# A change to a kernel

A Trainium2 kernel in raw Bass. Each change is traced through the code before it is run; then its result is given, and at the end why.

## The inputs

From the reference program:

~~~python
D_MODEL = 1024
BATCH = 1
SEQ = 256
DEPTH = 2
N_MIXERS = 2
N_A_LAYERS = (DEPTH + 1) // 2
N_B_LAYERS = DEPTH // 2
NORM_EPS = 1e-6
A_WIDTH = 2 * D_MODEL
A_GROUPS = 8
A_CHUNK = 128
A_GROUP_DIM = A_WIDTH // A_GROUPS
B_HEADS = 4
B_KEY_DIM = D_MODEL // 2
B_VAL_DIM = D_MODEL
B_HEAD_K = B_KEY_DIM // B_HEADS
B_HEAD_V = B_VAL_DIM // B_HEADS
B_GATE_RANK = 16
B_GATE_NORM = 16.0
B_CHUNK = 64
B_PROJ = 2 * B_KEY_DIM + 2 * B_VAL_DIM + B_GATE_RANK
P_HEADS = 8
P_NKEYS = 128
P_EXPERTS = P_NKEYS * P_NKEYS
P_QDIM = 256
P_HALF = P_QDIM // 2
P_TOPK = 16
P_BLOCK = 128
kernel_name = "hybrid_gmlp_gla_peer_trunk"
_drawn_inputs = setup_inputs
def setup_inputs(seed: int = 0) -> dict:
    key = jax.random.key(seed)
    ks = jax.random.split(key, 24)
    f32 = jnp.float32
    def nrm(k, shape, scale):
        return jax.random.normal(k, shape, f32) * scale
    return {
        "x": nrm(ks[0], (BATCH, SEQ, D_MODEL), 1.0),
        "norm_mix": 1.0 + nrm(ks[1], (DEPTH, D_MODEL), 0.02),
        "norm_ffn": 1.0 + nrm(ks[2], (DEPTH, D_MODEL), 0.02),
        "final_norm": 1.0 + nrm(ks[3], (D_MODEL,), 0.02),
        "a_w_in": nrm(ks[4], (N_A_LAYERS, D_MODEL, 2 * A_WIDTH), D_MODEL ** -0.5),
        "a_b_in": nrm(ks[5], (N_A_LAYERS, 2 * A_WIDTH), 0.02),
        "a_ln_g": 1.0 + nrm(ks[6], (N_A_LAYERS, A_WIDTH), 0.02),
        "a_ln_b": nrm(ks[7], (N_A_LAYERS, A_WIDTH), 0.02),
        "a_w_s": nrm(ks[8], (N_A_LAYERS, A_GROUPS, A_CHUNK, A_CHUNK), A_CHUNK ** -0.5),
        "a_b_s": 1.0 + nrm(ks[9], (N_A_LAYERS, A_GROUPS, A_CHUNK), 0.02),
        "a_w_out": nrm(ks[10], (N_A_LAYERS, A_WIDTH, D_MODEL), A_WIDTH ** -0.5),
        "b_w_in": nrm(ks[11], (N_B_LAYERS, D_MODEL, B_PROJ), D_MODEL ** -0.5),
        "b_w_g2": nrm(ks[12], (N_B_LAYERS, B_GATE_RANK, B_KEY_DIM), B_GATE_RANK ** -0.5),
        "b_b_g": nrm(ks[13], (N_B_LAYERS, B_KEY_DIM), 0.02),
        "b_norm": 1.0 + nrm(ks[14], (N_B_LAYERS, B_HEAD_V), 0.02),
        "b_w_out": nrm(ks[15], (N_B_LAYERS, B_VAL_DIM, D_MODEL), B_VAL_DIM ** -0.5),
        "p_w_q": nrm(ks[16], (DEPTH, D_MODEL, P_HEADS * P_QDIM), D_MODEL ** -0.5),
        "p_k1": nrm(ks[17], (DEPTH, P_NKEYS, P_HALF), P_HALF ** -0.5),
        "p_k2": nrm(ks[18], (DEPTH, P_NKEYS, P_HALF), P_HALF ** -0.5),
        "p_u": nrm(ks[19], (DEPTH, P_EXPERTS, D_MODEL), D_MODEL ** -0.5),
        "p_v": nrm(ks[20], (DEPTH, P_EXPERTS, D_MODEL), P_HEADS ** -0.5),
    }
def setup_inputs(seed=0):
    import zlib
    import numpy as np
    out = dict(_drawn_inputs(seed))
    spreads = {}
    factors = {'final_norm': 2.986, 'b_b_g': 6.669, 'b_norm': 3.887}
    for name, (base, spread) in spreads.items():
        noise = np.random.default_rng([zlib.crc32(name.encode()), seed]).standard_normal(out[name].shape)
        drawn = base * np.exp(spread * noise) if base else spread * noise
        out[name] = __import__('jax').numpy.asarray(drawn.astype(out[name].dtype))
    for name, factor in factors.items():
        out[name] = (out[name] * factor).astype(out[name].dtype)
    return out
~~~

## The kernel

This version passes the check below. Parts that the changes do not touch are left out, as marked.

~~~python
from contextlib import ExitStack
import numpy as np
import concourse.bass as bass
from concourse import mybir
F32 = mybir.dt.float32
F32R = mybir.dt.float32r
BF16 = mybir.dt.bfloat16
U32 = mybir.dt.uint32
ALU = mybir.AluOpType
ACT = mybir.ActivationFunctionType
AX = mybir.AxisListType
P = 128
D = 1024
KB = D // P
T = 256
TT = T // P
TILE = 1024
BANK = 512
EPS = 1e-6
A_WIDTH = 2048
A_GROUPS = 8
A_GDIM = A_WIDTH // A_GROUPS
A_BLOCKS = 2 * A_WIDTH // TILE
YB = A_WIDTH // P
B_HEADS = 4
B_HK = 128
B_HV = 256
B_KEY = B_HEADS * B_HK
B_RANK = 16
B_LEVELS = 7
P_HEADS = 8
P_ROWS = 2 * P_HEADS
NK = 128
TOPK = 16
PICKS = P_HEADS * TOPK
N_SMALL = 6
GROUP = 4
GROUPS = T // GROUP
TURN_AT = 88
N_LATE = 2 * GROUPS // 4
RAW_SLOTS = 4
SPLIT_SLOTS = 2
LOWEST = -3.0e38
N_AIN = A_BLOCKS * KB
N_AOUT = YB
N_WQ = P_ROWS
N_EXP = NK
N_BQK = 2 * B_KEY // P
N_BVR = 2 * KB
N_BOUT = KB
AIN = 0
AOUT = AIN + N_AIN
WQ = [AOUT + N_AOUT, 0]
UT = [WQ[0] + N_WQ, 0]
VT = [UT[0] + N_EXP, 0]
BQK = VT[0] + N_EXP
BVR = BQK + N_BQK
BOUT = BVR + N_BVR
WQ[1] = BOUT + N_BOUT
UT[1] = WQ[1] + N_WQ
VT[1] = UT[1] + N_EXP
TILES = VT[1] + N_EXP
def lo_count(n):
    return n + 1 - N_LATE * sum(n >= VT[l] for l in range(2))
def trunk(nc, t, out):
    with ExitStack() as ctx:
        def sb(name, shape, dt=F32):
            return ctx.enter_context(nc.sbuf_tensor(name, shape, dt))
        def sem(name):
            return ctx.enter_context(nc.semaphore(name))
        raw = [sb(f"raw{s}", [P, TILE]) for s in range(RAW_SLOTS)]
        tile_hi = [sb(f"tile_hi{s}", [P, TILE], F32R) for s in range(SPLIT_SLOTS)]
        tile_lo = [sb(f"tile_lo{s}", [P, TILE], F32R) for s in range(SPLIT_SLOTS)]
        hT_hi = sb("hT_hi", [P, KB, T], F32R)
        hT_lo = sb("hT_lo", [P, KB, T], F32R)
        x = sb("x", [P, TT, D])
        consts = sb("consts", [P, 3, P])
        ident, iota, tri16 = consts[:, 0, :], consts[:, 1, :], consts[:, 2, :]
        keysT = sb("keysT", [P, 2, 2, NK])
        gains = sb("gains", [P, 4, KB])
        b_sT = sb("b_sT", [P, A_GROUPS])
        picks = sb("picks", [P, TT, 3, PICKS])
        picksT = sb("picksT", [P, 3, T])
# ... lines 84 to 86 left out
        rstd = sb("rstd", [P, TT])
# ... lines 88 to 91 left out
        def overlay(parts):
            with ExitStack() as own:
                return [own.enter_context(nc.sbuf_tensor(*p)) for p in parts]
# ... lines 95 to 103 left out
            ("pos_af", [P, P_HEADS, TOPK], F32),
            ("pos_bf", [P, P_HEADS, TOPK], F32),
        ])
        sb("reserved_small", [P, 2048])
        equal2, gelu_out = overlay([("equal2", [P, 2, P, GROUP], BF16), ("gelu_out", [P, 2, T], F32)])
        w_hi0, w_hi1, w_lo0, w_lo1 = overlay([(f"w_{n}", [P, T], F32R) for n in ("hi0", "hi1", "lo0", "lo1")])
        w_hi, w_lo = [w_hi0, w_hi1], [w_lo0, w_lo1]
# ... lines 111 to 114 left out
        (_, qT, scores, cand, look) = overlay([
            ("pad_peer", [P, 80 * T], F32),
            ("qT", [P, P_ROWS, T], F32),
            ("scores", [P, TT, P_ROWS, NK], F32),
            ("cand", [P, P_HEADS, TOPK * TOPK], F32),
            ("look", [P, P_HEADS, TOPK, TOPK], F32),
        ])
        (b_in, ln_g, ln_b, zv, zu, wsT, yT_hi, yT_lo) = overlay([
            ("b_in", [P, 2 * A_WIDTH], F32),
            ("ln_g", [P, A_WIDTH], F32),
            ("ln_b", [P, A_WIDTH], F32),
            ("zv", [P, TT, A_WIDTH], F32),
            ("zu", [P, TT, A_WIDTH], F32),
            ("wsT", [P, A_GROUPS, P], F32),
            ("yT_hi", [P, YB, T], F32R),
            ("yT_lo", [P, YB, T], F32R),
        ])
        (gq, gk, gcum, z_la, z_tmp, ed0, ed1, qe0, qe1, ke0, ke1, score_in, score_x, bv, br, bsg, bo, bg_row,
         bnorm_row, w_g2, w_g, masks, g_lrT, head_ms) = overlay([
            ("gq", [P, B_HEADS, T], F32),
            ("gk", [P, B_HEADS, T], F32),
            ("gcum", [P, B_HEADS, T], F32),
# ... lines 137 to 151 left out
            ("bnorm_row", [P, B_HV], F32),
            ("w_g2", [B_RANK, B_KEY], F32),
            ("w_g", [P, KB, B_RANK], F32),
            ("masks", [P, B_LEVELS + 1, P], U32),
            ("g_lrT", [B_RANK, T], F32),
            ("head_ms", [P, 4, TT * B_HEADS], F32),
        ])
        ed, qe, ke = [ed0, ed1], [qe0, qe1], [ke0, ke1]
        (_, hn, hT) = overlay([("pad_norm", [P, 112 * T], F32), ("hn", [P, TT, D], F32), ("hT", [P, KB, T], F32)])
        (_, final_row) = overlay([("pad_final", [P, 104 * T], F32), ("final_row", [P, D], F32)])
        psum = ctx.enter_context(nc.psum_tensor("psum", [P, 8, BANK], F32))
        raw_loaded = [sem(f"raw_loaded{s}") for s in range(RAW_SLOTS)]
        hi_ready, lo_ready, tile_used = sem("hi_ready"), sem("lo_ready"), sem("tile_used")
        numbers_ready = sem("numbers_ready")
        consts_loaded = sem("consts_loaded")
        x_loaded, small_loaded, gla_loaded, final_loaded = sem("x_loaded"), sem("small_loaded"), sem("gla_loaded"), sem("final_loaded")
        ws_masked = sem("ws_masked")
        dve_chain, act_chain = sem("dve_chain"), sem("act_chain")
        x_ready = [sem(f"x_ready{i}") for i in range(5)]
        squares = [sem(f"squares{i}") for i in range(5)]
        ms_ready = [sem(f"ms_ready{i}") for i in range(5)]
        rms_ready = [sem(f"rms_ready{i}") for i in range(5)]
        hn_ready = [sem(f"hn_ready{i}") for i in range(5)]
        hn_turned = [sem(f"hn_turned{i}") for i in range(4)]
        hT_ready = [sem(f"hT_ready{i}") for i in range(4)]
        hT_hi_ready = [sem(f"hT_hi_ready{i}") for i in range(4)]
        hT_lo_ready = [sem(f"hT_lo_ready{i}") for i in range(4)]
        ain_biased, ain_gelu = sem("ain_biased"), sem("ain_gelu")
# ... lines 180 to 196 left out
        gmat_done = [sem(f"gmat_done{l}") for l in range(2)]
        gated = [sem(f"gated{l}") for l in range(2)]
        w_hi_ready = [sem(f"w_hi_ready{l}") for l in range(2)]
        w_lo_ready = [sem(f"w_lo_ready{l}") for l in range(2)]
        glr_done, glr_copied, la_done, z_ready, la_abs, la_exp, la_ln, la_ready = (
            sem("glr_done"), sem("glr_copied"), sem("la_done"), sem("z_ready"), sem("la_abs"), sem("la_exp"), sem("la_ln"), sem("la_ready"))
# ... lines 203 to 205 left out
        bv_copied, sig_done, silu_done, o_done, o_squares, o_ms, o_rms, o_ready, o_turned, oT_hi_ready, oT_lo_ready = (
            sem("bv_copied"), sem("sig_done"), sem("silu_done"), sem("o_done"), sem("o_squares"), sem("o_ms"), sem("o_rms"),
            sem("o_ready"), sem("o_turned"), sem("oT_hi_ready"), sem("oT_lo_ready"))
        normed_out, stored = sem("normed_out"), sem("stored")
        def bank_pair(b, n=2):
            return psum[:, b:b + n, :].rearrange("p b c -> p (b c)")
        block = ctx.enter_context(nc.Block())
        @block.sync
        def _(sp):
            sp.dma_start(x[:, :, :], t["x"].rearrange("(h p) d -> p h d", p=P)).then_inc(x_loaded, 16)
            sp.dma_start(consts[:, :, :], t["consts"]).then_inc(consts_loaded, 16)
            sp.dma_start(gains[:, :, :], t["gains"]).then_inc(consts_loaded, 16)
            def load(src, slot):
                sp.dma_start(raw[slot][:, :], src).then_inc(raw_loaded[slot], 16)
            def stage(name, first, start, end, made=lo_ready, offset=None):
                if offset is None:
                    offset = lo_count(first + start - RAW_SLOTS) - (start - RAW_SLOTS)
                with sp.Fori(start // RAW_SLOTS, end // RAW_SLOTS) as i:
                    for s in range(RAW_SLOTS):
                        sp.wait_ge(made, i * RAW_SLOTS + (offset + s - RAW_SLOTS))
                        load(t[name][i * RAW_SLOTS + s], s)
            for s in range(RAW_SLOTS):
                load(t["a_in"][s], s)
            stage("a_in", AIN, RAW_SLOTS, N_AIN)
            stage("a_out", AOUT, 0, N_AOUT)
            for l in range(2):
                stage(f"w_q{l}", WQ[l], 0, N_WQ)
                early = N_EXP - N_LATE
                stage(f"u{l}", UT[l], 0, early + RAW_SLOTS)
                stage(f"u{l}", UT[l], early + RAW_SLOTS, N_EXP, late_lo_ready[l], 1 - early)
                for s in range(RAW_SLOTS):
                    sp.wait_ge(late_lo_ready[l], N_LATE - RAW_SLOTS + s + 1)
                    load(t[f"v{l}"][s], s)
                stage(f"v{l}", VT[l], RAW_SLOTS, N_EXP)
                if l == 0:
                    stage("b_qk", BQK, 0, N_BQK)
                    stage("b_vr", BVR, 0, N_BVR)
                    stage("b_out", BOUT, 0, N_BOUT)
            for h in range(TT):
                sp.wait_ge(normed_out, h + 1)
                sp.dma_start(out[h], hn[:, h, :]).then_inc(stored, 16)
            sp.wait_ge(stored, 16 * TT)
        @block.gpsimd
        def _(pool):
            small = [(wsT[:, :, :], t["w_sT"]), (b_sT[:, :], t["b_sT"]),
                     (b_in[:, :], t["b_in"].partition_broadcast(P)),
                     (ln_g[:, :], t["ln_g"].partition_broadcast(P)), (ln_b[:, :], t["ln_b"].partition_broadcast(P)),
                     (keysT[:, :, :, :], t["keysT"])]
            for dst, src in small:
                pool.dma_start(dst, src).then_inc(small_loaded, 16)
            pool.wait_ge(small_loaded, 16 * N_SMALL)
            pool.affine_select(out=wsT[:, :, :], in_=wsT[:, :, :], compare_op=ALU.is_ge, fill=0.0, base=0,
                               pattern=[[0, A_GROUPS], [1, P]], channel_multiplier=-1).then_inc(ws_masked, 1)
            def late_experts(l):
                pool.wait_ge(shifted[l], TT)
                pool.memset(acts[:, N_EXP - N_LATE:N_EXP, :], 1.0).then_inc(ones_ready[l], 1)
                first = UT[l] + N_EXP - N_LATE
                with pool.Fori(0, N_LATE // RAW_SLOTS) as i:
                    for c in range(RAW_SLOTS):
                        pool.wait_ge(hi_ready, i * RAW_SLOTS + (first + c + 1))
                        pool.tensor_tensor(tile_lo[c % SPLIT_SLOTS][:, :], raw[c][:, :], tile_hi[c % SPLIT_SLOTS][:, :].bitcast(F32),
                                           ALU.subtract).then_inc(late_lo_ready[l], 1)
            late_experts(0)
            pool.wait_ge(x_ready[2], 4)
            gla = [(masks[:, :, :], t["masks"]), (w_g[:, :, :], t["w_g"]), (w_g2[:, :], t["w_g2"]),
                   (bg_row[:, :], t["b_g"].partition_broadcast(P)), (bnorm_row[:, :], t["b_norm"].partition_broadcast(P))]
            for dst, src in gla:
                pool.dma_start(dst, src).then_inc(gla_loaded, 16)
            pool.memset(score_in[:, :, :], 0.0).then_inc(score_zeroed, 1)
            late_experts(1)
            pool.wait_ge(x_ready[4], 4)
            pool.dma_start(final_row[:, :], t["final_norm"].partition_broadcast(P)).then_inc(final_loaded, 16)
        @block.scalar
        def _(act):
            def hi(slot, raw_count, used):
                act.wait_ge(raw_loaded[slot], raw_count)
                if used is not None:
                    act.wait_ge(tile_used, used)
                act.activation(tile_hi[slot % SPLIT_SLOTS][:, :], raw[slot][:, :], ACT.Copy).then_inc(hi_ready, 1)
            def hi_at(n):
                hi(n % RAW_SLOTS, 16 * (n // RAW_SLOTS + 1), n - 1 if n >= SPLIT_SLOTS else None)
            def hi_in(i, c, first):
                n = first + c
                hi(n % RAW_SLOTS, i * 16 + 16 * (n // RAW_SLOTS + 1), i * RAW_SLOTS + (n - 1))
            chained = [0]
            def norm(i):
                for h in range(TT):
                    if i == 0:
                        act.wait_ge(x_loaded, 16)
                    else:
                        act.wait_ge(x_ready[i], 2 * h + 2)
                    act.activation(hn[:, h, :], x[:, h, :], ACT.Square, accum_out=sumsq[:, h:h + 1]).then_inc(squares[i], 1)
                if i == 0:
                    hi_at(0)
                    hi_at(1)
                for h in range(TT):
                    act.wait_ge(ms_ready[i], h + 1)
                    act.activation(rms[:, h:h + 1], meansq[:, h:h + 1], ACT.Sqrt).then_inc(rms_ready[i], 1)
                if i == 4:
                    return
                for h in range(TT):
                    act.wait_ge(hT_ready[i], h + 1)
                    act.activation(hT_hi[:, :, h * P:(h + 1) * P], hT[:, :, h * P:(h + 1) * P], ACT.Copy).then_inc(hT_hi_ready[i], 1)
            norm(0)
            def a_gelu(j):
                for h in range(TT):
                    act.wait_ge(ain_biased, 2 * TT * j + 2 * h + 2)
                    if j < 2:
                        z = zv[:, h, j * TILE:(j + 1) * TILE]
                        act.activation(z, z, ACT.Gelu, accum_out=v_sum[:, h, j:j + 1]).then_inc(ain_gelu, 1)
                    else:
                        z = zu[:, h, (j - 2) * TILE:(j - 1) * TILE]
                        act.activation(z, z, ACT.Gelu).then_inc(ain_gelu, 1)
# ... lines 319 to 413 left out
            hi_at(BQK)
            hi_at(BQK + 1)
            norm(2)
            act.wait_ge(glr_done, 1)
            act.activation(g_lrT[:, :], psum[0:B_RANK, 4, 0:T], ACT.Copy).then_inc(glr_copied, 1)
            for n in range(BQK + 2, BVR + 2):
                hi_at(n)
                c = n - 2 - BQK
                act.wait_ge(tile_used, BQK + c + 1)
                if c < B_HEADS:
                    act.activation(gq[:, c, :], psum[:, c % 4, 0:T], ACT.Copy, scale=float(B_HK) ** -0.5).then_inc(qk_copied, 1)
                else:
                    act.activation(gk[:, c - B_HEADS, :], psum[:, c % 4, 0:T], ACT.Copy).then_inc(qk_copied, 1)
# ... lines 427 to 465 left out
        def _(dve):
# ... lines 467 to 471 left out
            def lo_at(n):
                lo(n % RAW_SLOTS, n + 1)
            def lo_in(i, c, first):
                lo((first + c) % RAW_SLOTS, i * RAW_SLOTS + (first + c + 1))
            chain = [0]
            def did(ins):
                ins.then_inc(dve_chain, 1)
                chain[0] += 1
                return chain[0]
            def after(number):
                dve.wait_ge(dve_chain, number)
            def norm(i):
                for h in range(TT):
                    dve.wait_ge(squares[i], h + 1)
                    dve.tensor_scalar(meansq[:, h:h + 1], sumsq[:, h:h + 1], 1.0 / D, EPS, ALU.mult, ALU.add).then_inc(ms_ready[i], 1)
                for h in range(TT):
                    dve.wait_ge(rms_ready[i], h + 1)
                    after(did(dve.reciprocal(rstd[:, h:h + 1], rms[:, h:h + 1])))
                    dve.tensor_scalar(hn[:, h, :], x[:, h, :], rstd[:, h:h + 1], None, ALU.mult).then_inc(hn_ready[i], 1)
                    if i == 4:
                        dve.wait_ge(hn_ready[4], h + 1)
                        dve.wait_ge(final_loaded, 16)
                        dve.tensor_tensor(hn[:, h, :], hn[:, h, :], final_row[:, :], ALU.mult).then_inc(normed_out, 1)
                if i == 4:
                    return
                if i == 0:
                    lo_at(0)
                    lo_at(1)
                for h in range(TT):
                    dve.wait_ge(hn_turned[i], h + 1)
                    cols = slice(h * P, (h + 1) * P)
                    dve.tensor_tensor(hT[:, :, cols], bank_pair(2 * h).rearrange("p (a b) -> p a b", a=KB),
                                      gains[:, i, :].unsqueeze(2).broadcast_to([P, KB, P]), ALU.mult).then_inc(hT_ready[i], 1)
                for h in range(TT):
                    dve.wait_ge(hT_hi_ready[i], h + 1)
                    cols = slice(h * P, (h + 1) * P)
                    dve.tensor_tensor(hT_lo[:, :, cols], hT[:, :, cols], hT_hi[:, :, cols].bitcast(F32),
                                      ALU.subtract).then_inc(hT_lo_ready[i], 1)
            def add_to_x(i, first_bank, last_tile):
                dve.wait_ge(tile_used, last_tile + 1)
                for b in range(4):
                    part = x[:, b // 2, (b % 2) * BANK:(b % 2 + 1) * BANK]
                    dve.tensor_tensor(part, psum[:, first_bank + b, :], part, ALU.add).then_inc(x_ready[i], 1)
            dve.wait_ge(x_loaded, 16)
            dve.wait_ge(consts_loaded, 16 * 2)
            norm(0)
            dve.tensor_copy(numbers16[:, :, :], iota.unsqueeze(2).broadcast_to([P, P, GROUP])).then_inc(numbers_ready, 1)
            dve.wait_ge(small_loaded, 16 * N_SMALL)
            def a_bias(j):
                dve.wait_ge(tile_used, (j + 1) * KB)
                for b in range(4):
                    h, cols = b // 2, (j % 2) * TILE + (b % 2) * BANK
# ... lines 524 to 720 left out
            lo_at(BQK + 1)
            add_to_x(2, 4, BQK - 1)
            norm(2)
            for n in range(BQK + 2, BVR + 2):
                lo_at(n)
                c = n - 2 - BQK
                if c == 0:
                    dve.wait_ge(la_done, TT)
                    dve.wait_ge(gla_loaded, 16 * 5)
                    dve.tensor_tensor(z_la[:, :, :], psum[:, 5:7, :], bg_row[:, :].unsqueeze(1).broadcast_to([P, TT, B_KEY]),
                                      ALU.add).then_inc(z_ready, 1)
                if c == 2:
                    dve.wait_ge(la_ln, 1)
                    dve.scalar_tensor_tensor(z_la[:, :, :].rearrange("p a b -> p (a b)"), z_la[:, :, :].rearrange("p a b -> p (a b)"), 0.0,
                                             z_tmp[:, :, :].rearrange("p a b -> p (a b)"), ALU.min, ALU.subtract).then_inc(la_ready, 1)
            def diff(L):
                e, flat = ed[L % 2], gcum
# ... lines 738 to 815 left out
        def _(pe):
            def product(o, a, b, start=False, stop=False):
                return pe.matmul(o, a, b, start=start, stop=stop, skip_group_check=True)
            def stationary_tile(slot, ready, bank, rest_ready):
                w_h, w_l = tile_hi[slot], tile_lo[slot]
                o = psum[:, bank, 0:T]
                pe.wait_ge(hi_ready, ready)
                for kb in range(KB):
                    w = w_h[:, kb * P:(kb + 1) * P]
                    product(o, w, hT_hi[:, kb, :], start=kb == 0)
                    product(o, w, hT_lo[:, kb, :])
                pe.wait_ge(*rest_ready)
                for kb in range(KB):
                    ins = product(o, w_l[:, kb * P:(kb + 1) * P], hT_hi[:, kb, :], stop=kb == KB - 1)
                ins.then_inc(tile_used, 1)
            def moving_tile(slot, ready, rest_ready, first_bank, a_hi, a_lo, start, stop, a_lo_ready=None):
                pe.wait_ge(hi_ready, ready)
                for a, first in ((a_hi, start), (a_lo, False)):
                    if a is a_lo and a_lo_ready is not None:
                        pe.wait_ge(*a_lo_ready)
                    for h in range(TT):
                        cols = slice(h * P, (h + 1) * P)
                        for d in range(2):
                            product(psum[:, first_bank + 2 * h + d, :], a[:, cols], tile_hi[slot][:, d * BANK:(d + 1) * BANK], start=first)
                pe.wait_ge(lo_ready, rest_ready)
                for h in range(TT):
                    cols = slice(h * P, (h + 1) * P)
                    for d in range(2):
                        ins = product(psum[:, first_bank + 2 * h + d, :], a_hi[:, cols], tile_lo[slot][:, d * BANK:(d + 1) * BANK], stop=stop)
                ins.then_inc(tile_used, 1)
            def turn(src, first_bank, blocks):
                for b in range(blocks):
                    ins = pe.transpose(psum[:, first_bank + b // 4, (b % 4) * P:(b % 4 + 1) * P], src[:, b * P:(b + 1) * P], ident)
                return ins
            def norm(i):
                for h in range(TT):
                    pe.wait_ge(hn_ready[i], h + 1)
                    turn(hn[:, h, :], 2 * h, KB).then_inc(hn_turned[i], 1)
            pe.wait_ge(consts_loaded, 16 * 2)
            norm(0)
            pe.wait_ge(hT_lo_ready[0], TT)
            for j in range(A_BLOCKS):
                if j >= 2:
                    pe.wait_ge(ain_biased, 4 * (j - 1))
                for kb in range(KB):
                    n = AIN + j * KB + kb
                    moving_tile(n % 2, n + 1, lo_count(n), 4 * (j % 2), hT_hi[:, kb, :], hT_lo[:, kb, :], kb == 0, kb == KB - 1)
            pe.wait_ge(v_normed, TT)
            pe.wait_ge(ws_masked, 1)
            for h in range(TT):
# ... lines 866 to 870 left out
            for h in range(TT):
                pe.wait_ge(y_ready, A_GROUPS * (h + 1))
                turn(zu[:, h, :], 4 * h, YB).then_inc(y_turned, 1)
            pe.wait_ge(yT_lo_ready, 4 * TT)
            for kb in range(YB):
                n = AOUT + kb
                moving_tile(n % 2, n + 1, lo_count(n), 0, yT_hi[:, kb, :], yT_lo[:, kb, :], kb == 0, kb == YB - 1)
            def peer(l):
                norm(1 + 2 * l)
                pe.wait_ge(hT_lo_ready[1 + 2 * l], TT)
                for c in range(RAW_SLOTS):
                    n = WQ[l] + c
                    stationary_tile(n % 2, n + 1, c, (lo_ready, lo_count(n)))
                with pe.Fori(1, N_WQ // RAW_SLOTS) as i:
                    for c in range(RAW_SLOTS):
                        pe.wait_ge(q_copied[l], i * RAW_SLOTS + (c + 1 - RAW_SLOTS))
# ... lines 887 to 899 left out
                def expert_tile(i, c, rest=None):
                    pe.wait_ge(gelu_done[l], i * RAW_SLOTS + (c + 1 - RAW_SLOTS))
                    stationary_tile(c % 2, i * RAW_SLOTS + (UT[l] + c + 1), c,
                                    rest or (lo_ready, i * RAW_SLOTS + lo_count(UT[l] + c)))
# ... lines 904 to 916 left out
                def gate_matrices(g, ready, bank_out):
                    pe.wait_ge(onehot1_ready[l], ready)
                    pe.wait_ge(onehot2_ready[l], ready)
                    if bank_out is not None:
                        pe.wait_ge(gated[l], bank_out)
                    for c in range(GROUP):
                        ins = product(psum[:, 4 + g % 4, c * P:(c + 1) * P], onehot1[:, g % 2, c, :], onehot2[:, g % 2, c, :],
                                      start=True, stop=True)
                    ins.then_inc(gmat_done[l], 1)
# ... lines 926 to 932 left out
                        for g in (2 * c, 2 * c + 1):
                            gate_matrices(g, i * 8 + (g + 1), i * 8 + (g - 3))
                        expert_tile(i + (N_EXP - N_LATE) // RAW_SLOTS, c, (late_lo_ready[l], i * RAW_SLOTS + (c + 1)))
                def value_tile(slot, ready, rest_ready, k, start, stop):
                    pe.wait_ge(w_hi_ready[l], k + 1)
                    moving_tile(slot, ready, rest_ready, 4, w_hi[slot], w_lo[slot], start, stop, (w_lo_ready[l], k + 1))
                for k in range(RAW_SLOTS):
                    value_tile(k % 2, VT[l] + k + 1, lo_count(VT[l] + k), k, k == 0, False)
                with pe.Fori(1, N_EXP // RAW_SLOTS - 1) as i:
                    for c in range(RAW_SLOTS):
                        value_tile(c % 2, i * RAW_SLOTS + (VT[l] + c + 1), i * RAW_SLOTS + lo_count(VT[l] + c), i * RAW_SLOTS + c, False, False)
                for k in range(N_EXP - RAW_SLOTS, N_EXP):
                    value_tile(k % 2, VT[l] + k + 1, lo_count(VT[l] + k), k, False, k == N_EXP - 1)
            peer(0)
            norm(2)
            pe.wait_ge(hT_lo_ready[2], TT)
            pe.wait_ge(gla_loaded, 16 * 5)
            for kb in range(KB):
                ins = product(psum[0:B_RANK, 4, 0:T], w_g[:, kb, :], hT[:, kb, :], start=kb == 0, stop=kb == KB - 1)
            ins.then_inc(glr_done, 1)
            for c in range(N_BQK):
                n = BQK + c
                if c >= 4:
                    pe.wait_ge(qk_copied, c - 3)
                stationary_tile(n % 2, n + 1, c % 4, (lo_ready, lo_count(n)))
                if c == 0:
                    pe.wait_ge(glr_copied, 1)
                    for h in range(TT):
                        product(psum[:, 5 + h, :], g_lrT[:, h * P:(h + 1) * P], w_g2[:, :], start=True, stop=True).then_inc(la_done, 1)
# ... lines 962 to 1009 left out
            for h in range(TT):
                pe.wait_ge(o_ready, h + 1)
                turn(bo[:, h, :], 4 + 2 * h, KB).then_inc(o_turned, 1)
            pe.wait_ge(oT_lo_ready, TT)
            for kb in range(KB):
                n = BOUT + kb
                moving_tile(n % 2, n + 1, lo_count(n), 0, hT_hi[:, kb, :], hT_lo[:, kb, :], kb == 0, kb == KB - 1)
            peer(1)
def _layout(i):
    a = {k: np.asarray(v) for k, v in i.items()}
    def moving(w, blocks):
        kb = w.shape[0] // P
        return w.reshape(kb, P, blocks, TILE).transpose(2, 0, 1, 3).reshape(blocks * kb, P, TILE)
    def stationary(w):
        n = w.shape[1] // P
        return w.reshape(KB, P, n, P).transpose(2, 1, 0, 3).reshape(n, P, TILE)
    s, tk = np.arange(P)[:, None], np.arange(P)[None, :]
    masks = [((s ^ tk) >> j == 1) & (tk > s) for j in range(B_LEVELS)] + [s == tk]
    b_w = a["b_w_in"][0]
    v_first = np.concatenate([a["a_w_in"][0][:, A_WIDTH:], a["a_w_in"][0][:, :A_WIDTH]], axis=1)
    r = {
        "x": a["x"][0],
        "a_in": moving(v_first, A_BLOCKS),
        "a_out": moving(a["a_w_out"][0], 1),
        "b_in": np.concatenate([a["a_b_in"][0][A_WIDTH:], a["a_b_in"][0][:A_WIDTH]]),
        "ln_g": a["a_ln_g"][0],
        "ln_b": a["a_ln_b"][0],
        "w_sT": a["a_w_s"][0].transpose(2, 0, 1),
        "b_sT": a["a_b_s"][0].T,
        "gains": np.stack([a[k][l].reshape(KB, P).T for l in range(2) for k in ("norm_mix", "norm_ffn")], axis=1),
        "final_norm": a["final_norm"],
        "keysT": np.stack([np.stack([a[k][l].T for k in ("p_k1", "p_k2")], axis=1) for l in range(2)], axis=1),
        "b_qk": stationary(b_w[:, :2 * B_KEY]),
        "b_vr": moving(b_w[:, 2 * B_KEY:2 * B_KEY + 2 * D], 2),
        "w_g": b_w[:, 2 * B_KEY + 2 * D:].reshape(KB, P, B_RANK).transpose(1, 0, 2),
        "w_g2": a["b_w_g2"][0],
        "b_g": a["b_b_g"][0],
        "b_norm": a["b_norm"][0],
        "b_out": moving(a["b_w_out"][0], 1),
        "consts": np.stack([np.eye(P), np.broadcast_to(np.arange(P), (P, P)), (s <= tk) / 16.0], axis=1).astype(np.float32),
        "masks": np.stack(masks, axis=1).astype(np.uint32),
    }
    for l in range(2):
        r[f"w_q{l}"] = stationary(a["p_w_q"][l])
        r[f"u{l}"] = a["p_u"][l].reshape(NK, NK, KB, P).transpose(1, 3, 2, 0).reshape(NK, P, TILE)
        r[f"v{l}"] = a["p_v"][l].reshape(NK, NK, D).transpose(1, 0, 2)
    return {k: np.ascontiguousarray(v) for k, v in r.items()}
def kernel(**inputs):
# ... lines 1058 to 1061 left out
    t = {k: nc.dram_tensor(f"in_{k}", v.shape, mybir.dt.from_np(v.dtype), kind="ExternalInput").ap() for k, v in arrays.items()}
    out = nc.dram_tensor("out_0", (TT, P, D), F32, kind="ExternalOutput").ap()
# ... lines 1064 to 1067 left out
~~~

## The check

Each version is built for the chip and then run in the instruction-level simulator with its race detector on. The run must end, and the outputs must be finite and agree with the reference within bounds. A version can fail by a data race, a semaphore race, a deadlock, NaN or inf, wrong values, a read of memory that it has not written, or a refusal by the build. The simulator fills memory that was never written with NaN and refuses most reads of bytes that still belong to an earlier tile.

## Change 1, to the kernel above

~~~diff
--- before.py
+++ after.py
@@ -77,7 +77,6 @@
         consts = sb("consts", [P, 3, P])
         ident, iota, tri16 = consts[:, 0, :], consts[:, 1, :], consts[:, 2, :]
         keysT = sb("keysT", [P, 2, 2, NK])
-        gains = sb("gains", [P, 4, KB])
         b_sT = sb("b_sT", [P, A_GROUPS])
         picks = sb("picks", [P, TT, 3, PICKS])
         picksT = sb("picksT", [P, 3, T])
@@ -104,6 +103,7 @@
             ("pos_af", [P, P_HEADS, TOPK], F32),
             ("pos_bf", [P, P_HEADS, TOPK], F32),
         ])
+        (gain_row,) = overlay([("gain_row", [P, D], F32)])
         sb("reserved_small", [P, 2048])
         equal2, gelu_out = overlay([("equal2", [P, 2, P, GROUP], BF16), ("gelu_out", [P, 2, T], F32)])
         w_hi0, w_hi1, w_lo0, w_lo1 = overlay([(f"w_{n}", [P, T], F32R) for n in ("hi0", "hi1", "lo0", "lo1")])
@@ -130,7 +130,7 @@
             ("yT_lo", [P, YB, T], F32R),
         ])
         (gq, gk, gcum, z_la, z_tmp, ed0, ed1, qe0, qe1, ke0, ke1, score_in, score_x, bv, br, bsg, bo, bg_row,
-         bnorm_row, w_g2, w_g, masks, g_lrT, head_ms) = overlay([
+         bnorm_row, w_g2, w_g, w_g_hi, w_g_lo, masks, g_lrT, head_ms) = overlay([
             ("gq", [P, B_HEADS, T], F32),
             ("gk", [P, B_HEADS, T], F32),
             ("gcum", [P, B_HEADS, T], F32),
@@ -152,19 +152,24 @@
             ("bnorm_row", [P, B_HV], F32),
             ("w_g2", [B_RANK, B_KEY], F32),
             ("w_g", [P, KB, B_RANK], F32),
+            ("w_g_hi", [P, KB, B_RANK], F32R),
+            ("w_g_lo", [P, KB, B_RANK], F32R),
             ("masks", [P, B_LEVELS + 1, P], U32),
             ("g_lrT", [B_RANK, T], F32),
             ("head_ms", [P, 4, TT * B_HEADS], F32),
         ])
         ed, qe, ke = [ed0, ed1], [qe0, qe1], [ke0, ke1]
-        (_, hn, hT) = overlay([("pad_norm", [P, 112 * T], F32), ("hn", [P, TT, D], F32), ("hT", [P, KB, T], F32)])
-        (_, final_row) = overlay([("pad_final", [P, 104 * T], F32), ("final_row", [P, D], F32)])
+        (_, hn) = overlay([("pad_norm", [P, 112 * T], F32), ("hn", [P, TT, D], F32)])
         psum = ctx.enter_context(nc.psum_tensor("psum", [P, 8, BANK], F32))
         raw_loaded = [sem(f"raw_loaded{s}") for s in range(RAW_SLOTS)]
         hi_ready, lo_ready, tile_used = sem("hi_ready"), sem("lo_ready"), sem("tile_used")
         numbers_ready = sem("numbers_ready")
         consts_loaded = sem("consts_loaded")
-        x_loaded, small_loaded, gla_loaded, final_loaded = sem("x_loaded"), sem("small_loaded"), sem("gla_loaded"), sem("final_loaded")
+        x_loaded = [sem(f"x_loaded{h}") for h in range(TT)]
+        gain_loaded = [sem(f"gain_loaded{i}") for i in range(5)]
+        small_loaded, w_g_loaded, gla_loaded = sem("small_loaded"), sem("w_g_loaded"), sem("gla_loaded")
+        w_g_hi_ready, w_g_lo_ready = sem("w_g_hi_ready"), sem("w_g_lo_ready")
+        half_done = [sem(f"half_done{i}") for i in range(5)]
         ws_masked = sem("ws_masked")
         dve_chain, act_chain = sem("dve_chain"), sem("act_chain")
         x_ready = [sem(f"x_ready{i}") for i in range(5)]
@@ -173,7 +178,6 @@
         rms_ready = [sem(f"rms_ready{i}") for i in range(5)]
         hn_ready = [sem(f"hn_ready{i}") for i in range(5)]
         hn_turned = [sem(f"hn_turned{i}") for i in range(4)]
-        hT_ready = [sem(f"hT_ready{i}") for i in range(4)]
         hT_hi_ready = [sem(f"hT_hi_ready{i}") for i in range(4)]
         hT_lo_ready = [sem(f"hT_lo_ready{i}") for i in range(4)]
         ain_biased, ain_gelu = sem("ain_biased"), sem("ain_gelu")
@@ -206,15 +210,15 @@
         bv_copied, sig_done, silu_done, o_done, o_squares, o_ms, o_rms, o_ready, o_turned, oT_hi_ready, oT_lo_ready = (
             sem("bv_copied"), sem("sig_done"), sem("silu_done"), sem("o_done"), sem("o_squares"), sem("o_ms"), sem("o_rms"),
             sem("o_ready"), sem("o_turned"), sem("oT_hi_ready"), sem("oT_lo_ready"))
-        normed_out, stored = sem("normed_out"), sem("stored")
+        stored = sem("stored")
         def bank_pair(b, n=2):
             return psum[:, b:b + n, :].rearrange("p b c -> p (b c)")
         block = ctx.enter_context(nc.Block())
         @block.sync
         def _(sp):
-            sp.dma_start(x[:, :, :], t["x"].rearrange("(h p) d -> p h d", p=P)).then_inc(x_loaded, 16)
+            for h in range(TT):
+                sp.dma_start(x[:, h, :], t["x"][h * P:(h + 1) * P]).then_inc(x_loaded[h], 16)
             sp.dma_start(consts[:, :, :], t["consts"]).then_inc(consts_loaded, 16)
-            sp.dma_start(gains[:, :, :], t["gains"]).then_inc(consts_loaded, 16)
             def load(src, slot):
                 sp.dma_start(raw[slot][:, :], src).then_inc(raw_loaded[slot], 16)
             def stage(name, first, start, end, made=lo_ready, offset=None):
@@ -242,11 +246,16 @@
                     stage("b_vr", BVR, 0, N_BVR)
                     stage("b_out", BOUT, 0, N_BOUT)
             for h in range(TT):
-                sp.wait_ge(normed_out, h + 1)
+                sp.wait_ge(hn_ready[4], h + 1)
                 sp.dma_start(out[h], hn[:, h, :]).then_inc(stored, 16)
             sp.wait_ge(stored, 16 * TT)
         @block.gpsimd
         def _(pool):
+            def load_gain(i, free, count):
+                if free is not None:
+                    pool.wait_ge(free, count)
+                pool.dma_start(gain_row[:, :], t["gains"][i].partition_broadcast(P)).then_inc(gain_loaded[i], 16)
+            load_gain(0, None, 0)
             small = [(wsT[:, :, :], t["w_sT"]), (b_sT[:, :], t["b_sT"]),
                      (b_in[:, :], t["b_in"].partition_broadcast(P)),
                      (ln_g[:, :], t["ln_g"].partition_broadcast(P)), (ln_b[:, :], t["ln_b"].partition_broadcast(P)),
@@ -265,16 +274,19 @@
                         pool.wait_ge(hi_ready, i * RAW_SLOTS + (first + c + 1))
                         pool.tensor_tensor(tile_lo[c % SPLIT_SLOTS][:, :], raw[c][:, :], tile_hi[c % SPLIT_SLOTS][:, :].bitcast(F32),
                                            ALU.subtract).then_inc(late_lo_ready[l], 1)
+            load_gain(1, hn_ready[0], TT)
             late_experts(0)
+            load_gain(2, gmat_done[0], GROUPS)
             pool.wait_ge(x_ready[2], 4)
-            gla = [(masks[:, :, :], t["masks"]), (w_g[:, :, :], t["w_g"]), (w_g2[:, :], t["w_g2"]),
+            pool.dma_start(w_g[:, :, :], t["w_g"]).then_inc(w_g_loaded, 16)
+            gla = [(masks[:, :, :], t["masks"]), (w_g2[:, :], t["w_g2"]),
                    (bg_row[:, :], t["b_g"].partition_broadcast(P)), (bnorm_row[:, :], t["b_norm"].partition_broadcast(P))]
             for dst, src in gla:
                 pool.dma_start(dst, src).then_inc(gla_loaded, 16)
             pool.memset(score_in[:, :, :], 0.0).then_inc(score_zeroed, 1)
+            load_gain(3, hn_ready[2], TT)
             late_experts(1)
-            pool.wait_ge(x_ready[4], 4)
-            pool.dma_start(final_row[:, :], t["final_norm"].partition_broadcast(P)).then_inc(final_loaded, 16)
+            load_gain(4, gmat_done[1], GROUPS)
         @block.scalar
         def _(act):
             def hi(slot, raw_count, used):
@@ -289,23 +301,25 @@
                 hi(n % RAW_SLOTS, i * 16 + 16 * (n // RAW_SLOTS + 1), i * RAW_SLOTS + (n - 1))
             chained = [0]
             def norm(i):
+                act.preload_act_table(ACT.Sqrt)
                 for h in range(TT):
                     if i == 0:
-                        act.wait_ge(x_loaded, 16)
+                        act.wait_ge(x_loaded[h], 16)
                     else:
                         act.wait_ge(x_ready[i], 2 * h + 2)
                     act.activation(hn[:, h, :], x[:, h, :], ACT.Square, accum_out=sumsq[:, h:h + 1]).then_inc(squares[i], 1)
-                if i == 0:
-                    hi_at(0)
-                    hi_at(1)
-                for h in range(TT):
                     act.wait_ge(ms_ready[i], h + 1)
                     act.activation(rms[:, h:h + 1], meansq[:, h:h + 1], ACT.Sqrt).then_inc(rms_ready[i], 1)
                 if i == 4:
                     return
-                for h in range(TT):
-                    act.wait_ge(hT_ready[i], h + 1)
-                    act.activation(hT_hi[:, :, h * P:(h + 1) * P], hT[:, :, h * P:(h + 1) * P], ACT.Copy).then_inc(hT_hi_ready[i], 1)
+                if i == 0:
+                    hi_at(0)
+                    hi_at(1)
+                for b in range(2 * TT):
+                    h, half = b // 2, b % 2
+                    act.wait_ge(hn_turned[i], b + 1)
+                    act.activation(hT_hi[:, 4 * half:4 * half + 4, h * P:(h + 1) * P],
+                                   psum[:, b, :].rearrange("p (a b) -> p a b", a=4), ACT.Copy).then_inc(hT_hi_ready[i], 1)
             norm(0)
             def a_gelu(j):
                 for h in range(TT):
@@ -414,6 +428,8 @@
             hi_at(BQK)
             hi_at(BQK + 1)
             norm(2)
+            act.wait_ge(w_g_loaded, 16)
+            act.activation(w_g_hi[:, :, :], w_g[:, :, :], ACT.Copy).then_inc(w_g_hi_ready, 1)
             act.wait_ge(glr_done, 1)
             act.activation(g_lrT[:, :], psum[0:B_RANK, 4, 0:T], ACT.Copy).then_inc(glr_copied, 1)
             for n in range(BQK + 2, BVR + 2):
@@ -484,36 +500,32 @@
                 for h in range(TT):
                     dve.wait_ge(squares[i], h + 1)
                     dve.tensor_scalar(meansq[:, h:h + 1], sumsq[:, h:h + 1], 1.0 / D, EPS, ALU.mult, ALU.add).then_inc(ms_ready[i], 1)
-                for h in range(TT):
                     dve.wait_ge(rms_ready[i], h + 1)
                     after(did(dve.reciprocal(rstd[:, h:h + 1], rms[:, h:h + 1])))
-                    dve.tensor_scalar(hn[:, h, :], x[:, h, :], rstd[:, h:h + 1], None, ALU.mult).then_inc(hn_ready[i], 1)
-                    if i == 4:
-                        dve.wait_ge(hn_ready[4], h + 1)
-                        dve.wait_ge(final_loaded, 16)
-                        dve.tensor_tensor(hn[:, h, :], hn[:, h, :], final_row[:, :], ALU.mult).then_inc(normed_out, 1)
+                    dve.wait_ge(gain_loaded[i], 16)
+                    dve.scalar_tensor_tensor(hn[:, h, :], x[:, h, :], rstd[:, h:h + 1], gain_row[:, :], ALU.mult, ALU.mult).then_inc(hn_ready[i], 1)
                 if i == 4:
                     return
                 if i == 0:
                     lo_at(0)
                     lo_at(1)
-                for h in range(TT):
-                    dve.wait_ge(hn_turned[i], h + 1)
-                    cols = slice(h * P, (h + 1) * P)
-                    dve.tensor_tensor(hT[:, :, cols], bank_pair(2 * h).rearrange("p (a b) -> p a b", a=KB),
-                                      gains[:, i, :].unsqueeze(2).broadcast_to([P, KB, P]), ALU.mult).then_inc(hT_ready[i], 1)
-                for h in range(TT):
-                    dve.wait_ge(hT_hi_ready[i], h + 1)
-                    cols = slice(h * P, (h + 1) * P)
-                    dve.tensor_tensor(hT_lo[:, :, cols], hT[:, :, cols], hT_hi[:, :, cols].bitcast(F32),
-                                      ALU.subtract).then_inc(hT_lo_ready[i], 1)
+                for b in range(2 * TT):
+                    h, half = b // 2, b % 2
+                    dve.wait_ge(hT_hi_ready[i], b + 1)
+                    place = (slice(None), slice(4 * half, 4 * half + 4), slice(h * P, (h + 1) * P))
+                    dve.tensor_tensor(hT_lo[place], psum[:, b, :].rearrange("p (a b) -> p a b", a=4),
+                                      hT_hi[place].bitcast(F32), ALU.subtract).then_inc(hT_lo_ready[i], 1)
             def add_to_x(i, first_bank, last_tile):
-                dve.wait_ge(tile_used, last_tile + 1)
                 for b in range(4):
+                    if b == 0:
+                        dve.wait_ge(half_done[i], 1)
+                    if b == 2:
+                        dve.wait_ge(tile_used, last_tile + 1)
                     part = x[:, b // 2, (b % 2) * BANK:(b % 2 + 1) * BANK]
                     dve.tensor_tensor(part, psum[:, first_bank + b, :], part, ALU.add).then_inc(x_ready[i], 1)
-            dve.wait_ge(x_loaded, 16)
-            dve.wait_ge(consts_loaded, 16 * 2)
+            for h in range(TT):
+                dve.wait_ge(x_loaded[h], 16)
+            dve.wait_ge(consts_loaded, 16)
             norm(0)
             dve.tensor_copy(numbers16[:, :, :], iota.unsqueeze(2).broadcast_to([P, P, GROUP])).then_inc(numbers_ready, 1)
             dve.wait_ge(small_loaded, 16 * N_SMALL)
@@ -721,12 +733,14 @@
             lo_at(BQK + 1)
             add_to_x(2, 4, BQK - 1)
             norm(2)
+            dve.wait_ge(w_g_hi_ready, 1)
+            dve.tensor_tensor(w_g_lo[:, :, :], w_g[:, :, :], w_g_hi[:, :, :].bitcast(F32), ALU.subtract).then_inc(w_g_lo_ready, 1)
             for n in range(BQK + 2, BVR + 2):
                 lo_at(n)
                 c = n - 2 - BQK
                 if c == 0:
                     dve.wait_ge(la_done, TT)
-                    dve.wait_ge(gla_loaded, 16 * 5)
+                    dve.wait_ge(gla_loaded, 16 * 4)
                     dve.tensor_tensor(z_la[:, :, :], psum[:, 5:7, :], bg_row[:, :].unsqueeze(1).broadcast_to([P, TT, B_KEY]),
                                       ALU.add).then_inc(z_ready, 1)
                 if c == 2:
@@ -816,20 +830,37 @@
         def _(pe):
             def product(o, a, b, start=False, stop=False):
                 return pe.matmul(o, a, b, start=start, stop=stop, skip_group_check=True)
-            def stationary_tile(slot, ready, bank, rest_ready):
+            def stationary_tile(slot, ready, bank, rest_ready, hT_lo_wait=None):
                 w_h, w_l = tile_hi[slot], tile_lo[slot]
                 o = psum[:, bank, 0:T]
                 pe.wait_ge(hi_ready, ready)
                 for kb in range(KB):
                     w = w_h[:, kb * P:(kb + 1) * P]
                     product(o, w, hT_hi[:, kb, :], start=kb == 0)
-                    product(o, w, hT_lo[:, kb, :])
+                    if hT_lo_wait is None:
+                        product(o, w, hT_lo[:, kb, :])
+                if hT_lo_wait is not None:
+                    pe.wait_ge(*hT_lo_wait)
+                    for kb in range(KB):
+                        product(o, w_h[:, kb * P:(kb + 1) * P], hT_lo[:, kb, :])
                 pe.wait_ge(*rest_ready)
                 for kb in range(KB):
                     ins = product(o, w_l[:, kb * P:(kb + 1) * P], hT_hi[:, kb, :], stop=kb == KB - 1)
                 ins.then_inc(tile_used, 1)
-            def moving_tile(slot, ready, rest_ready, first_bank, a_hi, a_lo, start, stop, a_lo_ready=None):
+            def moving_tile(slot, ready, rest_ready, first_bank, a_hi, a_lo, start, stop, a_lo_ready=None, half=None):
                 pe.wait_ge(hi_ready, ready)
+                if half is not None:
+                    pe.wait_ge(*(a_lo_ready or (hi_ready, ready)))
+                    for h in range(TT):
+                        cols = slice(h * P, (h + 1) * P)
+                        for a, w in ((a_hi, tile_hi), (a_lo, tile_hi), (a_hi, tile_lo)):
+                            if w is tile_lo:
+                                pe.wait_ge(lo_ready, rest_ready)
+                            for d in range(2):
+                                ins = product(psum[:, first_bank + 2 * h + d, :], a[:, cols], w[slot][:, d * BANK:(d + 1) * BANK],
+                                              stop=w is tile_lo)
+                        ins.then_inc(half if h == 0 else tile_used, 1)
+                    return
                 for a, first in ((a_hi, start), (a_lo, False)):
                     if a is a_lo and a_lo_ready is not None:
                         pe.wait_ge(*a_lo_ready)
@@ -850,16 +881,18 @@
             def norm(i):
                 for h in range(TT):
                     pe.wait_ge(hn_ready[i], h + 1)
-                    turn(hn[:, h, :], 2 * h, KB).then_inc(hn_turned[i], 1)
-            pe.wait_ge(consts_loaded, 16 * 2)
+                    for half in range(2):
+                        turn(hn[:, h, half * BANK:(half + 1) * BANK], 2 * h + half, KB // 2).then_inc(hn_turned[i], 1)
+                pe.wait_ge(hT_hi_ready[i], 2 * TT)
+            pe.wait_ge(consts_loaded, 16)
             norm(0)
-            pe.wait_ge(hT_lo_ready[0], TT)
             for j in range(A_BLOCKS):
                 if j >= 2:
                     pe.wait_ge(ain_biased, 4 * (j - 1))
                 for kb in range(KB):
                     n = AIN + j * KB + kb
-                    moving_tile(n % 2, n + 1, lo_count(n), 4 * (j % 2), hT_hi[:, kb, :], hT_lo[:, kb, :], kb == 0, kb == KB - 1)
+                    moving_tile(n % 2, n + 1, lo_count(n), 4 * (j % 2), hT_hi[:, kb, :], hT_lo[:, kb, :], kb == 0, kb == KB - 1,
+                                (hT_lo_ready[0], 2 * TT) if n == AIN else None)
             pe.wait_ge(v_normed, TT)
             pe.wait_ge(ws_masked, 1)
             for h in range(TT):
@@ -874,13 +907,13 @@
             pe.wait_ge(yT_lo_ready, 4 * TT)
             for kb in range(YB):
                 n = AOUT + kb
-                moving_tile(n % 2, n + 1, lo_count(n), 0, yT_hi[:, kb, :], yT_lo[:, kb, :], kb == 0, kb == YB - 1)
+                moving_tile(n % 2, n + 1, lo_count(n), 0, yT_hi[:, kb, :], yT_lo[:, kb, :], kb == 0, kb == YB - 1,
+                            half=half_done[1] if kb == YB - 1 else None)
             def peer(l):
                 norm(1 + 2 * l)
-                pe.wait_ge(hT_lo_ready[1 + 2 * l], TT)
                 for c in range(RAW_SLOTS):
                     n = WQ[l] + c
-                    stationary_tile(n % 2, n + 1, c, (lo_ready, lo_count(n)))
+                    stationary_tile(n % 2, n + 1, c, (lo_ready, lo_count(n)), (hT_lo_ready[1 + 2 * l], 2 * TT) if c == 0 else None)
                 with pe.Fori(1, N_WQ // RAW_SLOTS) as i:
                     for c in range(RAW_SLOTS):
                         pe.wait_ge(q_copied[l], i * RAW_SLOTS + (c + 1 - RAW_SLOTS))
@@ -933,23 +966,29 @@
                         for g in (2 * c, 2 * c + 1):
                             gate_matrices(g, i * 8 + (g + 1), i * 8 + (g - 3))
                         expert_tile(i + (N_EXP - N_LATE) // RAW_SLOTS, c, (late_lo_ready[l], i * RAW_SLOTS + (c + 1)))
-                def value_tile(slot, ready, rest_ready, k, start, stop):
+                def value_tile(slot, ready, rest_ready, k, start, stop, half=None):
                     pe.wait_ge(w_hi_ready[l], k + 1)
-                    moving_tile(slot, ready, rest_ready, 4, w_hi[slot], w_lo[slot], start, stop, (w_lo_ready[l], k + 1))
+                    moving_tile(slot, ready, rest_ready, 4, w_hi[slot], w_lo[slot], start, stop, (w_lo_ready[l], k + 1), half)
                 for k in range(RAW_SLOTS):
                     value_tile(k % 2, VT[l] + k + 1, lo_count(VT[l] + k), k, k == 0, False)
                 with pe.Fori(1, N_EXP // RAW_SLOTS - 1) as i:
                     for c in range(RAW_SLOTS):
                         value_tile(c % 2, i * RAW_SLOTS + (VT[l] + c + 1), i * RAW_SLOTS + lo_count(VT[l] + c), i * RAW_SLOTS + c, False, False)
                 for k in range(N_EXP - RAW_SLOTS, N_EXP):
-                    value_tile(k % 2, VT[l] + k + 1, lo_count(VT[l] + k), k, False, k == N_EXP - 1)
+                    value_tile(k % 2, VT[l] + k + 1, lo_count(VT[l] + k), k, False, k == N_EXP - 1,
+                               half_done[2 + 2 * l] if k == N_EXP - 1 else None)
             peer(0)
             norm(2)
-            pe.wait_ge(hT_lo_ready[2], TT)
-            pe.wait_ge(gla_loaded, 16 * 5)
+            pe.wait_ge(w_g_hi_ready, 1)
             for kb in range(KB):
-                ins = product(psum[0:B_RANK, 4, 0:T], w_g[:, kb, :], hT[:, kb, :], start=kb == 0, stop=kb == KB - 1)
+                product(psum[0:B_RANK, 4, 0:T], w_g_hi[:, kb, :], hT_hi[:, kb, :], start=kb == 0)
+            pe.wait_ge(w_g_lo_ready, 1)
+            pe.wait_ge(hT_lo_ready[2], 2 * TT)
+            for kb in range(KB):
+                product(psum[0:B_RANK, 4, 0:T], w_g_lo[:, kb, :], hT_hi[:, kb, :])
+                ins = product(psum[0:B_RANK, 4, 0:T], w_g_hi[:, kb, :], hT_lo[:, kb, :], stop=kb == KB - 1)
             ins.then_inc(glr_done, 1)
+            pe.wait_ge(gla_loaded, 16 * 4)
             for c in range(N_BQK):
                 n = BQK + c
                 if c >= 4:
@@ -1013,7 +1052,8 @@
             pe.wait_ge(oT_lo_ready, TT)
             for kb in range(KB):
                 n = BOUT + kb
-                moving_tile(n % 2, n + 1, lo_count(n), 0, hT_hi[:, kb, :], hT_lo[:, kb, :], kb == 0, kb == KB - 1)
+                moving_tile(n % 2, n + 1, lo_count(n), 0, hT_hi[:, kb, :], hT_lo[:, kb, :], kb == 0, kb == KB - 1,
+                            half=half_done[3] if kb == KB - 1 else None)
             peer(1)
 def _layout(i):
     a = {k: np.asarray(v) for k, v in i.items()}
@@ -1036,8 +1076,7 @@
         "ln_b": a["a_ln_b"][0],
         "w_sT": a["a_w_s"][0].transpose(2, 0, 1),
         "b_sT": a["a_b_s"][0].T,
-        "gains": np.stack([a[k][l].reshape(KB, P).T for l in range(2) for k in ("norm_mix", "norm_ffn")], axis=1),
-        "final_norm": a["final_norm"],
+        "gains": np.stack([a[k][l] for l in range(2) for k in ("norm_mix", "norm_ffn")] + [a["final_norm"]]),
         "keysT": np.stack([np.stack([a[k][l].T for k in ("p_k1", "p_k2")], axis=1) for l in range(2)], axis=1),
         "b_qk": stationary(b_w[:, :2 * B_KEY]),
         "b_vr": moving(b_w[:, 2 * B_KEY:2 * B_KEY + 2 * D], 2),
~~~

### Trace

1. Hunks, in order.
- `gains` leaves SBUF. `gain_row` [P, D] appears as an overlay in front of `reserved_small`.
- The GLA overlay gains `w_g_hi` and `w_g_lo`, F32R, 8*16*4 = 512 B each. `hT` and `final_row` go.
- Semaphores: `x_loaded` becomes two and `gain_loaded` is five. `w_g_loaded`, `w_g_hi_ready`, `w_g_lo_ready` and `half_done` are new. `hT_ready`, `normed_out` and `final_loaded` go.
- sync: x is loaded in two halves, and the stores wait on `hn_ready[4]`.
- gpsimd: `load_gain(0..4)`, with `w_g` on its own semaphore and `gla` cut to four DMAs.
- scalar `norm`: table preload, Square and Sqrt per h, then four Copies from PSUM banks 0-3 into `hT_hi`. It also splits `w_g`.
- vector `norm`: gain folded into `hn`, and `hT_lo` made from PSUM banks 0-3 minus `hT_hi`. `add_to_x` starts on `half_done`.
- tensor: late waits for `hT_lo`, the `half` path, half-row transposes, and a split `w_g` product.
- `_layout`: `gains` becomes five rows of 1024.

2. `gain_row` is 4096 B and `reserved_small` is 8192 B. `overlay` frees its tensors on return, so both start at one address, and `gain_row` shares bytes with the preceding overlay (partly left out: the peer scratch). Load 1 waits `hn_ready[0]` 2, the last reader of row 0. Load 2 waits `gmat_done[0]` 64, after all gate matrices of that layer. Load 3 waits `hn_ready[2]` 2, and load 4 waits `gmat_done[1]` 64. Each norm waits its own `gain_loaded[i]` 16. Exact users of the scratch are unseen, so nothing is charged here.

3. Do `x_loaded[h]` and `consts_loaded` still count correctly? Each half of x raises its own semaphore by 16. The scalar engine waits per half and the vector engine waits for both. `consts` alone raises `consts_loaded`, and both waits are now 16. `gla` has four DMAs, and the waits are 16*4. All agree.

4. Can the interleaved `norm` deadlock? Scalar: Square h=0, `squares` 1, then it waits `ms_ready` 1. Vector waits `squares` 1, writes `meansq`, raises `ms_ready`, and waits `rms_ready` 1. Scalar Sqrt raises that. h=1 repeats with 2. For i=0, both engines run tiles 0 and 1 afterwards: scalar `hi_at(0)`, `hi_at(1)` need only `raw_loaded`, and vector `lo_at` needs `hi_ready` 1 and 2. The gain for i=0 is the first Pool DMA. No cycle is seen.

5. Transposes: for h=0, half=0, `turn(hn[:, 0, 0:512], 0, 4)` fills bank 0, columns 0-511. Then (0,1) fills bank 1, (1,0) bank 2 and (1,1) bank 3. `hn_turned` reaches 1, 2, 3, 4. The scalar Copy for b waits `hn_turned[i]` b+1 and reads bank b, while PE moves on to bank b+1. Between those two, the accesses are on different banks and ordered.

6. The vector read of the same banks: `dve.wait_ge(hT_hi_ready[i], b + 1)`, then `dve.tensor_tensor(hT_lo[place], psum[:, b, :]...`, raising `hT_lo_ready[i]`. Who may overwrite bank b before this read ends? Formerly vector read PSUM into `hT`, and PE waited `hT_lo_ready[0]` before its first matmul. That wait is removed. PE's `norm` now ends with `pe.wait_ge(hT_hi_ready[i], 2 * TT)`, which covers the scalar reads only.

7. First tile after `norm(0)`: j=0, kb=0, n=AIN=0, so `moving_tile(0, 1, 1, 4*0 = 0, ..., True, False, (hT_lo_ready[0], 4))`. Inside: `pe.wait_ge(hi_ready, ready)` with 1, which scalar met before its four Copies. The loop's first pass has `a is a_hi`, so the test `if a is a_lo and a_lo_ready is not None` skips the wait. Four matmuls with start=True go to banks 0, 1, 2, 3. Only the second pass waits `hT_lo_ready[0]` 4.

8. Does something else order vector's reads before those four writes? PE's facts are `hn_ready`, `consts_loaded`, `hT_hi_ready[0]` 4 and `hi_ready` 1. The last two come from scalar, and scalar never waits for `hT_lo_ready` in `norm`. Vector's bank 3 read begins only once `hT_hi_ready[0]` is 4, exactly the value that releases PE. So bank 3 is read with no edge to the matmul into bank 3, and banks 0-2 likewise have only a lower start bound, with no completion bound. `lo_ready` is not waited until the third pass. The suspicion holds.

9. Consequence: the Trainium skill on PSUM says that two engines on one bank and quadrant at once collide, and that the hardware does not arbitrate. Vector may also read a matmul partial instead of the transposed row, which would spoil `hT_lo`. Timing does not rescue the order, since no semaphore carries it.

10. The same in `peer`: after `norm(1)`, c=0 calls `stationary_tile(..., bank 0, ..., (hT_lo_ready[1], 4))`. Its first loop writes `psum[:, 0, 0:256]` with `hT_hi` before `pe.wait_ge(*hT_lo_wait)`. Vector's b=0 read of bank 0 is unordered with it. `norm(3)` repeats this. In `norm(2)` the early product goes to bank 4, while vector reads banks 0-3, and `hT_lo_ready[2]` 4 comes before the bank 0 tile, so that case is clean.

11. `half_done`: in the last a_out tile, h=0 finishes banks 0 and 1 with all three terms, then its increment sits on the last matmul. Matmuls complete in program order by the Trainium skill on the TensorEngine. Vector adds banks 0 and 1 while PE writes 2 and 3, then waits `tile_used`. Value tiles do so on banks 4-7. `x_ready` still rises to 4. Clean.

12. `hn` with the gain: `scalar_tensor_tensor` reads x, a [P,1] `rstd` after its `after(...)` wait, and `gain_row`, all in SBUF. `w_g_hi` is written by scalar after `w_g_loaded` 16, and `w_g_lo` by vector after `w_g_hi_ready`; PE waits both. The store waits `hn_ready[4]` h+1, which is now the final write. `hT` has no reader left in the printed lines.

13. Ranking. The missing edge from vector's PSUM reads of banks 0-3 to PE's first matmuls into them appears at the very first tile, on every schedule as an ordering gap. Wrong values would be a later effect of it. The forecast is that the race detector reports a PSUM conflict between PE and the vector engine just after `norm(0)`.

Verdict before the run: it fails with a data race (chance of passing: 5 in 100).

### Result

The version failed with a data race.

~~~text
PsumBankConflict: PSUM bank conflict (core 0): PE WRITE(psum) and the earlier DVE READ(psum) both use PSUM bank 0, partitions 0-31, and nothing orders them: the earlier instruction is DVE instruction #9 and engine PE is only synchronized with DVE instructions through #6.
Prior Instruction I-2948 : DVE TensorTensor wait:S[hT_hi_ready0]>=1 out=[dt.float32r@hT_lo_set:[[2048, 128], [256, 4], [1, 128]]] in=[dt.float32@psum_set:[[4096, 128], [1, 512]], dt.float32@hT_hi_set:[[2048, 128], [256, 4], [1, 128]]] op=AluOpType.subtract  update:S[hT_lo_ready0]++1
Current Instruction I-5632 :  PE Matmult wait:S[hi_ready]>=1 out=[dt.float32@psum_set:[[4096, 128], [1, 512]]] in=[dt.float32r@tile_hi0_set:[[1024, 128], [1, 512]], dt.float32r@hT_hi_set:[[2048, 128], [1, 128]]] start_tensor_calc=True stop_tensor_calc=False tile_size=(128, 128) tile_position=(0, 0) 
~~~

## Trying a fix

Step 8 found this fault, and step 10 its repeat in `peer`: DVE instruction #9 is the bank 0 read that fills `hT_lo`, while PE knows DVE only through #6. Turning `hn` into banks 4-7, except in `norm(2)`, separates them and keeps the late wait.

~~~diff
--- before.py
+++ after.py
@@ -214,4 +214,6 @@
         def bank_pair(b, n=2):
             return psum[:, b:b + n, :].rearrange("p b c -> p (b c)")
+        def norm_bank(i):
+            return 0 if i == 2 else 4
         block = ctx.enter_context(nc.Block())
         @block.sync
@@ -320,5 +322,5 @@
                     act.wait_ge(hn_turned[i], b + 1)
                     act.activation(hT_hi[:, 4 * half:4 * half + 4, h * P:(h + 1) * P],
-                                   psum[:, b, :].rearrange("p (a b) -> p a b", a=4), ACT.Copy).then_inc(hT_hi_ready[i], 1)
+                                   psum[:, norm_bank(i) + b, :].rearrange("p (a b) -> p a b", a=4), ACT.Copy).then_inc(hT_hi_ready[i], 1)
             norm(0)
             def a_gelu(j):
@@ -514,5 +516,5 @@
                     dve.wait_ge(hT_hi_ready[i], b + 1)
                     place = (slice(None), slice(4 * half, 4 * half + 4), slice(h * P, (h + 1) * P))
-                    dve.tensor_tensor(hT_lo[place], psum[:, b, :].rearrange("p (a b) -> p a b", a=4),
+                    dve.tensor_tensor(hT_lo[place], psum[:, norm_bank(i) + b, :].rearrange("p (a b) -> p a b", a=4),
                                       hT_hi[place].bitcast(F32), ALU.subtract).then_inc(hT_lo_ready[i], 1)
             def add_to_x(i, first_bank, last_tile):
@@ -883,5 +885,5 @@
                     pe.wait_ge(hn_ready[i], h + 1)
                     for half in range(2):
-                        turn(hn[:, h, half * BANK:(half + 1) * BANK], 2 * h + half, KB // 2).then_inc(hn_turned[i], 1)
+                        turn(hn[:, h, half * BANK:(half + 1) * BANK], norm_bank(i) + 2 * h + half, KB // 2).then_inc(hn_turned[i], 1)
                 pe.wait_ge(hT_hi_ready[i], 2 * TT)
             pe.wait_ge(consts_loaded, 16)
~~~

The first tiles after norms 0, 1 and 3 write banks 0-3 while the transposes sit in banks 4-7, and `hT_lo_ready` at 4 precedes every later use of those. `norm(2)` keeps banks 0-3 beside its bank 4 product. Counts and space stay. The new risk is an older reader of banks 4-7; `yT_lo_ready` and `oT_lo_ready` likely cover those. A hidden fault around `gain_row` and the unprinted scratch weighs more. Chance of passing: 77 in 100.

The patched version passed the check.

The run confirms that the reported conflict is gone and that `norm(0)`, `norm(1)` and `norm(3)` pass with transposes in banks 4-7; it was not run on a chip. The patch cures the fault and gives up no late `hT_lo` wait. `norm_bank` also mends the repeat in `peer`, though no run tested that site alone. The forecast's "likely cover those" rested on left-out lines; the check raised no objection there.

## Why change 1 failed

The rule that decides the case is that a bank and quadrant may be rewritten only after every engine that reads them has finished, and one reader's semaphore says nothing of another's unless the first reader waited for the other, by its own wait or through another engine's. It follows from the Trainium skill on PSUM, which asks for a semaphore guard by bank and quadrant. Before the change, the `hT_lo_ready` waits ahead of the first tiles also covered VectorE's earlier PSUM reads.

A run on a chip could come out wrong: by the same page, simultaneous accesses of this kind are not arbitrated, raise an error and corrupt reads. No run on a chip is shown here.

The trace in hindsight. The forecast before the first run was right. Steps 6 to 8 decided it, and they hold.

Step 10's second site, `stationary_tile` on bank 0 in `peer`, was not reported by the failing run, which stopped at the first tile. The patched version does not have it, because the transposes of `norm(1)` and `norm(3)` use banks 4 to 7. Step 10 also cleared `norm(2)`, and the patched version passes with that norm's banks unchanged. Step 2 left the users of the shared scratch open; the patched version keeps the `gain_row` overlay, and the check raised no objection there.

To carry over. When a change turns a PSUM bank into a source for two engines and moves one engine's completion wait later, check that the next write into the bank is ordered after every reader, by its own wait or through another engine's, and not only after the reader whose output it consumes.
